# A change to a kernel

A Trainium2 kernel in raw Bass. Each change is traced through the code before it is run; then its result is given, and at the end why.

## The inputs

From the reference program:

~~~python
D_MODEL = 1024
BATCH = 1
SEQ = 1024
DEPTH = 2
GRID_W = 64
CTX_LEN = 256
N_MIXERS = 4
EPS = 1e-6
ROPE_THETA = 10000.0
BLOCK = 128
N_FOURIER_GROUPS = 4
FOURIER_GROUP = D_MODEL // N_FOURIER_GROUPS
CONV_WIDTH = 3
MLA_HEADS = 16
MLA_Q_RANK = 256
MLA_KV_RANK = 128
MLA_NOPE = 128
MLA_ROPE = 64
MLA_V = 128
MLA_SCALE = (MLA_NOPE + MLA_ROPE) ** -0.5
GQA_Q_HEADS = 16
GQA_KV_HEADS = 4
GQA_GROUP = GQA_Q_HEADS // GQA_KV_HEADS
GQA_HEAD_DIM = 64
GQA_SCALE = GQA_HEAD_DIM ** -0.5
WINDOW = 128
N_EXPERTS = 16
N_EXPERT_GROUPS = 4
EXPERTS_PER_GROUP = N_EXPERTS // N_EXPERT_GROUPS
TOP_K = 2
EXPERT_FF = 256
N_FOURIER_LAYERS = (DEPTH + 3) // N_MIXERS
N_CONV_LAYERS = (DEPTH + 2) // N_MIXERS
N_MLA_LAYERS = (DEPTH + 1) // N_MIXERS
N_GQA_LAYERS = DEPTH // N_MIXERS
kernel_name = "hybrid_interleaved_diffusion_backbone"
~~~

The reference program's inputs, by name, type and shape:

~~~text
x: float32 [1, 1024, 1024]
c: float32 [1, 1024]
ctx: float32 [1, 256, 1024]
c_ctx: float32 [1024]
w_ada: float32 [2, 1024, 6144]
b_ada: float32 [2, 6144]
norm_mix: float32 [2, 1024]
norm_ffn: float32 [2, 1024]
fourier_w_out: float32 [1, 1024, 1024]
conv_w_in: float32 [1, 1024, 3072]
conv_w: float32 [1, 3, 1024]
conv_w_out: float32 [1, 1024, 1024]
mla_w_in: float32 [0, 1024, 448]
mla_q_norm: float32 [0, 256]
mla_kv_norm: float32 [0, 128]
mla_w_uq: float32 [0, 256, 3072]
mla_w_ukv: float32 [0, 128, 4096]
mla_q_gain: float32 [0, 192]
mla_k_gain: float32 [0, 192]
mla_w_out: float32 [0, 2048, 1024]
gqa_w_in: float32 [0, 1024, 1536]
gqa_q_gain: float32 [0, 64]
gqa_k_gain: float32 [0, 64]
gqa_sink: float32 [0, 16]
gqa_w_out: float32 [0, 1024, 1024]
router_w: float32 [1024, 16]
router_bias: float32 [16]
moe_w_gate: float32 [2, 16, 1024, 256]
moe_w_up: float32 [2, 16, 1024, 256]
moe_w_down: float32 [2, 16, 256, 1024]
~~~

## The kernel

This version passes the check below. Parts that the changes do not touch are left out, as marked.

~~~python
import numpy as np
from contextlib import ExitStack
import concourse.bass as bass
from concourse import mybir
P = 128
SEQ, D = 1024, 1024
NT = SEQ // P
NC = D // P
BANK = 512
GROUPS, GROUP = 4, 256
EXPERTS, EGROUPS, PER_GROUP, TOP = 16, 4, 4, 2
FF = 256
PAIRS = SEQ * TOP
MAX_SLOTS = (PAIRS + EXPERTS * (P - 1)) // P
# ... lines 15 to 18 left out
TILES = [(1, 2), (257, 2), (513, 2), (769, 2), (2, 4), (514, 4), (4, 8), (0, 8)]
# ... lines 20 to 22 left out
def dft_tables():
    n = np.arange(512)[:, None]
    def pos(rows, k):
        a = 2 * np.pi * ((n[:rows] * k[None, :]) % SEQ) / SEQ
        t = np.concatenate([np.cos(a), np.sin(a)], 1) / np.sqrt(SEQ * GROUP)
        return t.reshape(rows // P, P, -1).transpose(1, 0, 2).reshape(P, -1)
    j = np.arange(256)
    parts = [pos(512, 2 * j + 1), pos(256, 4 * j[:128] + 2), pos(128, 8 * j[:128] + 4), pos(128, 8 * j[:128])]
    d = np.arange(P)[:, None]
    for parity in range(2):
        a = 2 * np.pi * ((d * (2 * j[None, :128] + parity)) % GROUP) / GROUP
# ... lines 34 to 41 stand in the diff
    t[:, C_IDENT:C_IDENT + P] = np.eye(P)
    t[:, C_ONES:C_ONES + P] = 1
    t[:, C_LOWER:C_LOWER + P] = i[:, None] < i[None, :]
    t[:, C_ROW:C_ROW + P] = i
    t[:, C_PRIO:C_PRIO + PER_GROUP] = PER_GROUP - np.arange(PER_GROUP)
# ... lines 47 to 53 stand in the diff
             router_w, router_bias, moe_w_gate, moe_w_up, moe_w_down, tables, constants, out):
    f32, f32r, i32, u32 = mybir.dt.float32, mybir.dt.float32r, mybir.dt.int32, mybir.dt.uint32
    ALU, ACT, X_AXIS = mybir.AluOpType, mybir.ActivationFunctionType, mybir.AxisListType.X
    top = ExitStack()
    ds = bass.ds
    def sem(name):
        return top.enter_context(nc.semaphore(name))
# ... lines 61 to 65 left out
    class Region:
        def __init__(self, start):
            self.at = start
        def put(self, name, shape, dt=f32):
            t = nc.alloc_sbuf_tensor_at(name, shape, dt, offset=self.at)
            self.at += (width(shape) + 31) // 32 * 32
            return t
    x_rows, out_rows = x[0], out[0]
# ... lines 74 to 76 left out
    X = keep.put("X", [P, NT, D])
# ... lines 78 to 80 left out
    K = keep.put("K", [P, N_CONST])
    ident, ones, lower = (K[:, a:a + P] for a in (C_IDENT, C_ONES, C_LOWER))
    RW = keep.put("RW", [P, NC, EXPERTS])
# ... lines 84 to 86 left out
    SC = keep.put("SC", [P, NC])
    NM = keep.put("NM", [P, 2, NC])
    AC = keep.put("AC", [P, 3, NC])
    SHS = keep.put("SHS", [P, 2, GROUPS])
    SS, VAR, SD, RS, RT = (keep.put(n, [P, NT]) for n in ("SS", "VAR", "SD", "RS", "RT"))
    TOKI = keep.put("TOKI", [P, MAX_SLOTS], u32)
    WOF = keep.put("WOF", [P, MAX_SLOTS])
    SEID = keep.put("SEID", [P, MAX_SLOTS + 1], i32)
    POSI = keep.put("POSI", [P, TOP, NT], u32)
    SQ = keep.put("SQ", [P, D])
    ada_at = keep.at
    ACC = keep.put("ACC", [P, ADA])
    WA = [keep.put(f"WA{i}", [P, NC, ADA_BLOCK]) for i in range(2)]
    fourier_at = keep.at
    phase = keep.at
# ... lines 102 to 114 left out
    EF = [r.put(f"EF{i}", [P, 2, 2, N_FREQ]) for i in range(2)]
# ... lines 116 to 120 left out
    FT = Region(fourier_at).put("FT", [P, NC, SEQ])
    WF = Region(fold_at).put("WF", [P, NC, D])
    VS = Region(ada_at - width(SQ.shape)).put("VS", [P, 2, N_FOLD])
    ST = Region(ada_at - width(SQ.shape)).put("ST", [EXPERTS, SEQ])
    r = Region(phase)
    WGU = [r.put(f"WGU{i}", [P, NC, 2 * FF]) for i in range(2)]
    WD = [r.put(f"WD{i}", [P, FF // P, D]) for i in range(2)]
    XG = [r.put(f"XG{i}", [P, D]) for i in range(2)]
    XT = [r.put(f"XT{i}", [P, NC, P]) for i in range(2)]
    YO = [r.put(f"YO{i}", [P, D]) for i in range(2)]
    HE = [r.put(f"HE{i}", [P, FF]) for i in range(2)]
    HET = [r.put(f"HET{i}", [P, FF // P, P]) for i in range(2)]
    SG = r.put("SG", [P, FF])
    NF0 = Region(tables_at).put("NF0", [P, D])
    r = Region(ada_at)
    H = [r.put(f"H{i}", [P, D]) for i in range(4)]
    HTM = [r.put(f"HTM{i}", [P, NC, P]) for i in range(2)]
    r = Region(phase)
    SMALL = r.put("SMALL", [P, 24, NT, EXPERTS])
    TINY = r.put("TINY", [P, 24, 40])
# ... lines 141 to 147 stand in the diff
    zt_at = r.at
    ZT = r.put("ZT", [P, NC, SEQ])
    u_at = r.at
    U = r.put("U", [P, SEQ + 2])
    assert r.at <= base + width(arena.shape) - 32, (r.at - base, width(arena.shape))
    NF = Region(u_at).put("NF", [P, D])
    rows_at = base + width(X.shape) + 2 * width(XS[0].shape)
    r = Region(rows_at)
    WINL = [r.put(f"WINL{i}", [P, NC, P], f32r) for i in range(2)]
    WINH = [r.put(f"WINH{i}", [P, NC, P], f32r) for i in range(2)]
    r = Region(rows_at)
    WINR = [r.put(f"WINR{i}", [P, NC, P]) for i in range(2)]
# ... lines 160 to 162 left out
    HTF = [r.put(f"HTF{i}", [P, SEQ]) for i in range(2)]
# ... lines 164 to 167 left out
    r = Region(phase)
    WOL, WOH = r.put("WOL", [P, NC, D], f32r), r.put("WOH", [P, NC, D], f32r)
    r = Region(ada_at + width(ACC.shape))
    ZH = [r.put(f"ZH{i}", [P, NC, P], f32r) for i in range(2)]
    ZL = [r.put(f"ZL{i}", [P, NC, P], f32r) for i in range(2)]
    PS = top.enter_context(nc.psum_tensor("PS", [P, 8, BANK], f32))
# ... lines 174 to 180 stand in the diff
    wf_in = [sem(f"wf_in{i}") for i in range(GROUPS)]
    wout_in = [sem(f"wout_in{i}") for i in range(4)]
    x_in = [sem(f"x_in{i}") for i in range(4)]
    res_in = [sem(f"res_in{i}") for i in range(NT)]
    wa_in = [sem(f"wa_in{i}") for i in range(4)]
    win_in = [sem(f"win_in{i}") for i in range(2)]
    h_stored = [sem(f"h_stored{i}") for i in range(4)]
# ... lines 188 to 204 stand in the diff
    PAIR_LOOPS = (MAX_SLOTS - 3) // 2
    PARTS = (1, 2, 0)
    NORMS = ((0, 1, 2, 3), (4, 5), (6,), (7,))
    ADA_MIXER = 2 * D // ADA_BLOCK
    ADA_EARLY = ADA_MIXER // 4
    ADA_LOADS = ADA_EARLY + (N_ADA - ADA_MIXER) // 2
    WA_ALL = [WA[0][:], WA[1][:], WAE[:, 0], WAE[:, 1]]
    ALWAYS = PAIRS // P // 2
    SLOTS_OF = [(MAX_SLOTS + 1) // 2, MAX_SLOTS // 2]
    def ada_columns(layer, b):
        return w_ada[layer].rearrange("(p k) n -> p k n", k=NC)[:, :, ds(b * ADA_BLOCK, ADA_BLOCK)]
# ... lines 216 to 227 stand in the diff
    def _(sp):
        sp.dma_start(K[:], constants).then_inc(consts_in, 16)
# ... lines 230 to 234 left out
        for b in range(ADA_MIXER):
            if b >= 4:
                sp.wait_ge(wa_used, b - 3)
            load_ada(sp, 0, b, b % 4)
        for par in range(2):
            sp.wait_ge(wa_used, ADA_MIXER - 3 + par)
            load_ada(sp, 0, ADA_MIXER + par, par)
        with sp.Fori(ADA_MIXER // 2 + 1, N_ADA // 2) as i:
# ... lines 243 to 250 stand in the diff
            for j, w in enumerate((moe_w_gate, moe_w_up)):
                src = w[layer].rearrange("e d f -> (e d) f")[ds(e * D, D), :].rearrange("(c p) f -> p c f", p=P)
                sp.dma_start(WGU[par][:, :, j * FF:(j + 1) * FF], src).then_inc(wgu_in[par], 16)
# ... lines 254 to 261 stand in the diff
            e1 = expert_of(s + 1) if load1 else None
            if load2:
                sp.wait_ge(gu_mm, s + (b + 1))
                load_gate_up(layer, e2, par)
            if load1:
# ... lines 267 to 282 stand in the diff
            slot(layer, 0, 0, first=True)
            def pair(i):
                for k in range(2):
                    slot(layer, 2 * i + (1 + k), 1 - k)
            def skip_pair(i):
                for par in range(2):
                    n = layer * SLOTS_OF[par]
                    sp.wait_ge(wgu_in[par], i * 32 + (2 - par + n) * 32)
# ... lines 291 to 298 stand in the diff
                with sp.Else():
                    skip_pair(i)
            if layer == 0:
                with sp.Fori(0, ADA_MIXER // 2) as i:
                    for k in range(2):
                        slot(layer, 2 * i + (1 + k), 1 - k)
                        sp.wait_ge(wa_used, 2 * i + (N_ADA + k - 1))
                        load_ada(sp, 1, 2 * i + k, k)
            with sp.Fori(0 if layer else ADA_MIXER // 2, ALWAYS) as i:
                pair(i)
            with sp.Fori(ALWAYS, PAIR_LOOPS) as i:
# ... lines 310 to 323 stand in the diff
                    sp.dma_start(WINR[par][:], src).then_inc(win_in[par], 16)
                def load_ada_pair(j):
                    for k in range(2):
# ... lines 327 to 336 stand in the diff
                    sp.wait_ge(cin_mm, n + 2)
                    load_win(1, PARTS[n], (n + 1) % 2)
                with sp.Fori(1, NC // 2) as i:
                    for k in range(2):
                        for n in range(3):
                            sp.wait_ge(cin_mm, 6 * i + (3 * k + n - 1))
                            sp.sem_inc(win_free, 1)
# ... lines 344 to 347 left out
                sp.wait_ge(cin_mm, 3 * NC)
                for q in range(4):
# ... lines 350 to 359 stand in the diff
            pool.memset(ACC[:], 0.0).then_inc(acc_clear, 1)
# ... lines 361 to 374 stand in the diff
            used = slots_used(pool)
            gather(layer, 0, 0)
# ... lines 377 to 400 stand in the diff
        def link(ins):
            count[0] += 1
            ins.then_inc(act_step, 1)
            act.wait_ge(act_step, count[0])
# ... lines 405 to 419 left out
        def root(tiles=range(NT)):
# ... lines 421 to 438 left out
        def pt_scale(g):
            act.wait_ge(pt_dve, 2 * g + 1)
            nc.scalar.activation(PT[:, 2 * g], PT[:, 2 * g], ACT.Copy,
                                 scale=AC[:, 1, 2 * g:2 * g + 1]).then_inc(pt_scaled, 1)
# ... lines 443 to 464 left out
        for ch in range(4, NC):
            mix_evac(ch)
        act.wait_ge(ef_ready, GROUPS)
        for m, (first, step) in enumerate(TILES):
# ... lines 469 to 477 left out
        for layer in range(2):
# ... lines 479 to 522 left out
            def slot(s, par, more=True):
                b = layer * MAX_SLOTS
                act.wait_ge(gu_mm, s + (b + 1))
                act.wait_ge(he_ready, s + b)
                nc.scalar.activation(SG[:], bank(2)[:, 0:FF], ACT.Silu).then_inc(silu_g, 1)
                if more:
                    xt_evac(s + 1, 1 - par)
# ... lines 530 to 540 left out
            used = slots_used(act)
            done = layer * MAX_SLOTS + 2
            with act.Fori(ALWAYS, PAIR_LOOPS) as i:
# ... lines 544 to 546 left out
                with act.Else():
                    act.wait_ge(xt_act, 2 * i + done)
                    for sig in (silu_g, xt_act):
                        act.sem_inc(sig, 2)
            with act.If(used > 2 * PAIR_LOOPS):
                slot(MAX_SLOTS - 2, 1)
                slot(MAX_SLOTS - 1, 0, more=False)
            with act.Else():
                act.wait_ge(xt_act, 2 * PAIR_LOOPS + done)
                act.sem_inc(silu_g, 2)
                act.sem_inc(xt_act, 1)
# ... lines 558 to 580 stand in the diff
                    for half in range(2):
                        nc.scalar.activation(CB[half][:], bank(3 * half), ACT.Copy).then_inc(cb_ready, 1)
                def b_gate(j, read):
                    act.wait_ge(cin_mm, 3 * j + 3)
                    if read is not None:
                        act.wait_ge(z_ready, read)
# ... lines 587 to 594 stand in the diff
                high(2, 0, 2, 1)
                high(3, 1, 2, 2)
                b_gate(0, None)
                high(4, 0, 3, 3)
                c_gate(1)
                high(5, 1, 3, 4)
# ... lines 601 to 623 left out
    def _(dve):
        V = nc.vector
        count = [0]
        def link(ins):
            count[0] += 1
            ins.then_inc(dve_step, 1)
            dve.wait_ge(dve_step, count[0])
        norms = {"squares": 0, "roots": 0}
        def rstd(tiles=range(NT)):
# ... lines 633 to 656 left out
        def ada_block(dst, par, loads, step_at):
            dve.wait_ge(wa_in[par], loads * 16)
            for k in range(NC):
                ins = V.scalar_tensor_tensor(out=dst, in0=WA_ALL[par][:, k, :], scalar=SC[:, k:k + 1], in1=dst,
# ... lines 661 to 683 left out
        link(V.scalar_tensor_tensor(out=AC[:, 1, :], in0=bank(6)[:, NC:2 * NC], scalar=1.0, in1=NM[:, 0, :],
                                    op0=ALU.add, op1=ALU.mult))
# ... lines 686 to 717 left out
        for ch in range(4, NC):
# ... lines 719 to 735 left out
        for layer in range(2):
# ... lines 737 to 790 left out
            def tiny(i, n):
                return TINY[:, i, 0:n]
# ... lines 793 to 798 left out
            first, second, m1, m2 = t3(5), t3(6), t3(7), t3(8)
# ... lines 800 to 876 left out
            A = TOP * NT
            V.tensor_tensor(ROWHOT[:], row_f[:, :, None].to_broadcast([P, A, P]),
                            K[:, None, C_ROW:C_ROW + P].to_broadcast([P, A, P]), ALU.is_equal).then_inc(hot_ready, 1)
            link(V.tensor_tensor(SLOTHOT[:, :, 1, :], slot_f[:, :, None].to_broadcast([P, A, MAX_SLOTS]),
# ... lines 881 to 887 stand in the diff
                V.tensor_tensor(SLOTHOT[:, i * NT:(i + 1) * NT, 1, :], SLOTHOT[:, i * NT:(i + 1) * NT, 1, :],
# ... lines 889 to 895 stand in the diff
                dve.wait_ge(he_tr, s + (b + 1))
                V.tensor_copy(HET[par][:].rearrange("p f n -> p (f n)"), bank(3)[:, 0:FF]).then_inc(heT_ready, 1)
            def gated(s, par):
                dve.wait_ge(silu_g, s + (b + 1))
                V.tensor_tensor(HE[par][:], SG[:], bank(2)[:, FF:2 * FF], ALU.mult).then_inc(he_ready, 1)
# ... lines 901 to 910 stand in the diff
                s, par = 2 * i + (1 + k), 1 - k
# ... lines 912 to 918 stand in the diff
            for s in (1, 2):
# ... lines 920 to 926 stand in the diff
            def ada_of(i, k):
                if layer == 0:
                    ada_block(ACC[:, ds((2 * i + (k - 2)) * ADA_BLOCK, ADA_BLOCK)], k, i + ADA_LOADS,
                              (2 * i + (k - 2)) * (NC - 1) + count[0])
            def pair_if_used(i):
                with dve.If(used > 2 * i):
                    for k in range(2):
                        pair_slot(i, k)
                with dve.Else():
                    dve.wait_ge(yo_ready, 2 * i + b)
# ... lines 937 to 949 left out
            with dve.If(used > 2 * PAIR_LOOPS):
                for s in (MAX_SLOTS - 2, MAX_SLOTS - 1, MAX_SLOTS):
                    par = s % 2
                    heT_evac(s - 1, 1 - par)
                    if s < MAX_SLOTS:
# ... lines 955 to 961 stand in the diff
                dve.sem_inc(he_ready, 2)
                dve.sem_inc(xt_dve, 1)
                dve.sem_inc(yo_ready, 3)
            if layer == 0:
                dve.wait_ge(cols_mm, 2)
                link(V.tensor_copy(AC[:, 0, :], bank(6)[:, 0:NC]))
# ... lines 968 to 985 stand in the diff
                    dve.wait_ge(hT_high, ch + 1)
                    V.tensor_tensor(HTL[:, ch, :], HTF[ch % 2][:], HTH[:, ch, :].bitcast(f32),
                                    ALU.subtract).then_inc(hT_dve, 1)
                V.memset(U[:, 0:1], 0.0).then_inc(u_zero, 1)
                V.memset(U[:, SEQ + 1:SEQ + 2], 0.0).then_inc(u_zero, 1)
# ... lines 991 to 1000 stand in the diff
                        dve.wait_ge(cb_ready, 2 * j + (half + 1))
                        V.tensor_tensor(U[:, 1 + half * BANK:1 + (half + 1) * BANK], CB[half][:],
                                        bank(3 * half + 1), ALU.mult).then_inc(u_ready, 1)
                    dve.wait_ge(u_ready, 2 * j + 2)
                    at = j * per_block + b1
                    V.tensor_scalar(Z[:], U[:, 1:SEQ + 1], CW[:, 1, ds(j, 1)], None, ALU.mult).then_inc(dve_step, 1)
                    dve.wait_ge(dve_step, at + 1)
                    V.scalar_tensor_tensor(out=Z[:], in0=U[:, 0:SEQ], scalar=CW[:, 0, ds(j, 1)], in1=Z[:],
                                           op0=ALU.mult, op1=ALU.add).then_inc(dve_step, 1)
                    dve.wait_ge(dve_step, at + 2)
                    V.scalar_tensor_tensor(out=Z[:], in0=U[:, 2:SEQ + 2], scalar=CW[:, 2, ds(j, 1)], in1=Z[:],
                                           op0=ALU.mult, op1=ALU.add).then_inc(dve_step, 1)
                def gate(j):
# ... lines 1014 to 1016 left out
                    V.tensor_tensor(ZT[:, ds(j, 1), :].rearrange("p a n -> p (a n)"), Z[:], BB[:],
                                    ALU.mult).then_inc(z_ready, 1)
                    dve.wait_ge(z_ready, j + 1)
                    for k in range(2):
# ... lines 1021 to 1028 stand in the diff
                    taps(j)
                with dve.Fori(1, NC // 2) as i:
                    for k in range(2):
                        low(6 * i + 3 * k, k)
                        gate(2 * i + (k - 1))
                        low(6 * i + (3 * k + 1), 1 - k)
# ... lines 1035 to 1047 left out
    def _(pe):
        T = nc.tensor
        def columns():
            for j in range(2 * NC):
                ins = T.matmul(bank(6)[:, j:j + 1], ACC[:, j * P:(j + 1) * P], ones[:, 0:1], start=True, stop=True)
            ins.then_inc(cols_mm, 1)
        def row(piece, b):
            for h in range(2):
                ins = T.matmul(bank(b + h), ones, ACC[:, piece * D + h * BANK:piece * D + (h + 1) * BANK],
# ... lines 1057 to 1102 left out
        def fourier_out(m):
# ... lines 1104 to 1106 left out
            for ch in range(NC):
                if m == 0 and ch % 2 == 0:
                    pe.wait_ge(wf_in[ch // 2], 16)
                for h in range(2):
                    ins = T.matmul(bank(b + h), FT[:, ch, m * P:(m + 1) * P], WF[:, ch, h * BANK:(h + 1) * BANK],
# ... lines 1112 to 1137 left out
        for layer in range(2):
# ... lines 1139 to 1146 left out
            def hidden_transposed(m):
# ... lines 1148 to 1152 left out
                for ch in range(NC):
                    ins = T.transpose(bank(4, 2)[:, ch * P:(ch + 1) * P], H[m % 4][:, ch * P:(ch + 1) * P], ident)
# ... lines 1155 to 1167 left out
            for half in range(2):
                pe.wait_ge(scores_T, 2 * layer + half + 1)
                for m in range(4 * half, 4 * half + 4):
                    ins = T.transpose(bank(4)[:, m * EXPERTS:(m + 1) * EXPERTS], ST[:, m * P:(m + 1) * P],
# ... lines 1172 to 1178 left out
            for a in range(TOP * NT):
                ins = T.matmul(bank(5)[:, 0:2 * MAX_SLOTS], ROWHOT[:, a, :], SLOTHOT[:, a].rearrange("p k s -> p (k s)"),
                               start=a == 0, stop=a == TOP * NT - 1)
            ins.then_inc(table_mm, 1)
            def transposes(s, par, nth):
                pe.wait_ge(gathered[layer][par], nth * 16)
                for ch in range(NC):
                    ins = T.transpose(bank(0, 2)[:, ch * P:(ch + 1) * P], XG[par][:, ch * P:(ch + 1) * P], ident)
                ins.then_inc(xt_tr, 1)
            def gate_up(s, par, nth):
# ... lines 1189 to 1191 left out
                for ch in range(NC):
                    ins = T.matmul(bank(2), XT[par][:, ch, :], WGU[par][:, ch, :], start=ch == 0, stop=ch == NC - 1)
                ins.then_inc(gu_mm, 1)
            def hidden_transposes(s, par):
                for f in range(FF // P):
                    ins = T.transpose(bank(3)[:, f * P:(f + 1) * P], HE[par][:, f * P:(f + 1) * P], ident)
                ins.then_inc(he_tr, 1)
            def down(s, par, nth):
                pe.wait_ge(heT_ready, s + (b0 + 1))
                pe.wait_ge(wd_in[par], nth * 16 + layer * SLOTS_OF[par] * 16)
                for h in range(2):
                    for f in range(FF // P):
                        ins = T.matmul(bank(4 + h), HET[par][:, f, :], WD[par][:, f, h * BANK:(h + 1) * BANK],
                                       start=f == 0, stop=f == FF // P - 1)
                ins.then_inc(yd_mm, 1)
            def slot(s, par, nth, prev_nth, next_nth, more=True, last=False):
                pe.wait_ge(he_ready, s + b0)
                if not last:
                    gate_up(s, par, nth)
                hidden_transposes(s - 1, 1 - par)
                if more:
                    transposes(s + 1, 1 - par, next_nth)
                pe.wait_ge(yo_ready, s + (b0 - 1))
                down(s - 1, 1 - par, prev_nth)
# ... lines 1216 to 1228 left out
            used = slots_used(pe)
# ... lines 1230 to 1242 left out
            with pe.Else():
                pe.wait_ge(yd_mm, 2 * n + b0)
                pe.sem_inc(xt_tr, 1)
                pe.sem_inc(gu_mm, 2)
                pe.sem_inc(he_tr, 3)
                pe.sem_inc(yd_mm, 3)
# ... lines 1249 to 1270 stand in the diff
                            T.matmul(bank(b), WINH[par][:, ch, :], HTL[:, ch, cols], start=False, stop=False)
                        for half in range(2):
# ... lines 1273 to 1278 stand in the diff
                        cin(3 * j + idx, (j + idx) % 2, idx, 2 if j else None)
                with pe.Fori(1, NC // 2) as i:
# ... lines 1281 to 1283 left out
                pe.wait_ge(wa_used, 2 * N_ADA)
# ... lines 1285 to 1311 left out
~~~

## The check

Each version is built for the chip and then run in the instruction-level simulator with its race detector on. The run must end, and the outputs must be finite and agree with the reference within bounds. A version can fail by a data race, a semaphore race, a deadlock, NaN or inf, wrong values, a read of memory that it has not written, or a refusal by the build. The simulator fills memory that was never written with NaN and refuses most reads of bytes that still belong to an earlier tile.

## Change 1, to the kernel above

~~~diff
--- before.py
+++ after.py
@@ -34,8 +34,9 @@
         parts += [np.cos(a), np.sin(a), -np.sin(a)]
     return np.concatenate(parts, 1).astype(np.float32)
 C_IDENT, C_ONES, C_LOWER, C_ROW = 0, 128, 256, 384
-C_PRIO, C_TRI, C_STEP, C_TOKEN, C_SLOT = 512, 516, 772, 780, 788
-N_CONST = 788 + 40
+C_PRIO, C_TRI, C_STEP, C_TOKEN, C_SLOT = 512, 516, 772, 780, 796
+C_SPARE = C_SLOT + 40
+N_CONST = C_SPARE + 1
 def shape_constants():
     t = np.zeros((P, N_CONST), np.float32)
     i = np.arange(P)
@@ -47,7 +48,10 @@
     e = np.arange(EXPERTS)
     t[:, C_TRI:C_TRI + EXPERTS ** 2] = (e[None, :] < e[:, None]).reshape(-1)
     t[:, C_STEP:C_STEP + NT] = P * np.arange(NT)
-    t[:, C_TOKEN:C_TOKEN + NT] = i[:, None] + P * np.arange(NT)
+    for m, (first, step) in enumerate(TILES):
+        t[:, C_TOKEN + m] = first + step * i + 1
+        t[:, C_TOKEN + NT + m] = m * P + i + 1
+    t[:, C_SPARE] = SEQ + i + 1
     t[:, C_SLOT:C_SLOT + 40] = np.arange(40)
     return t
 def backbone(nc, x, c, w_ada, b_ada, norm_mix, norm_ffn, fourier_w_out, conv_w_in, conv_w, conv_w_out,
@@ -141,7 +145,6 @@
     ROWHOT = r.put("ROWHOT", [P, TOP * NT, P])
     SLOTHOT = r.put("SLOTHOT", [P, TOP * NT, 2, MAX_SLOTS])
     assert r.at <= base + width(arena.shape) - 32, (r.at - base, width(arena.shape))
-    CG = [Region(phase + 4096 * i).put(f"CG{i}", [P, D]) for i in range(8)]
     r = Region(phase)
     HTH = r.put("HTH", [P, NC, SEQ], f32r)
     HTL = r.put("HTL", [P, NC, SEQ], f32r)
@@ -174,7 +177,7 @@
     def bank(i, n=1):
         return PS[:, i:i + n, :].rearrange("p b n -> p (b n)")
     h_dram = [nc.dram_tensor(f"h_dram{i}", [SEQ, D], f32, kind="Internal").ap() for i in range(2)]
-    y_dram = [nc.dram_tensor(f"y_dram{i}", [MAX_SLOTS * P, D], f32, kind="Internal").ap() for i in range(2)]
+    x_dram = [nc.dram_tensor(f"x_dram{i}", [SEQ + P, D], f32, kind="Internal").ap() for i in range(2)]
     consts_in, small_in, c_in, tables_in = sem("consts_in"), sem("small_in"), sem("c_in"), sem("tables_in")
     bias_in, norm_row_in, out_done = (
         sem(n) for n in ("bias_in", "norm_row_in", "out_done"))
@@ -188,17 +191,18 @@
     gathered = [[sem(f"gathered{layer}_{i}") for i in range(2)] for layer in range(2)]
     wgu_in = [sem(f"wgu_in{i}") for i in range(2)]
     wd_in = [sem(f"wd_in{i}") for i in range(2)]
-    y_stored = [sem(f"y_stored{i}") for i in range(2)]
-    cg_in = [sem(f"cg_in{i}") for i in range(8)]
-    (y_filled, scores_T, pt_scaled, rs_ready, scaled, acc_clear, wa_used, silu_c, sq_done, var_ready, sd_ready, folds, cols_mm, cols_ready, step1_mm, pt_act,
+    x_stored = [sem(f"x_stored{i}") for i in range(2)]
+    y_scattered = [sem(f"y_scattered{i}") for i in range(2)]
+    x_back = [sem(f"x_back{i}") for i in range(NT)]
+    (y_added, moe_done, scores_T, pt_scaled, rs_ready, scaled, acc_clear, wa_used, silu_c, sq_done, var_ready, sd_ready, folds, cols_mm, cols_ready, step1_mm, pt_act,
      pt_dve, ef_ready, step2_mm, vs_ready, ft_act, ft_dve, rows_mm, row_evac, y_mm, x_ready, h_ready, h_tr,
      hT_ready, router_mm, scores_tr, mask_ready, rank_mm, hot_ready, table_mm, routed, xt_tr, xt_act, xt_dve,
-     gu_mm, silu_g, he_ready, he_tr, heT_ready, yd_mm, yo_ready, added, xn2_ready, conv_tr, hT_act,
+     gu_mm, silu_g, he_ready, he_tr, heT_ready, yd_mm, yo_ready, xn2_ready, conv_tr, hT_act,
      win_free, wout_high, wout_low, z_high, z_low, win_high, win_low, hT_high, hT_dve, cin_mm, cb_ready, bb_ready, u_ready, z_ready, u_zero) = (
-        sem(n) for n in ("y_filled scores_T pt_scaled rs_ready scaled acc_clear wa_used silu_c sq_done var_ready sd_ready folds cols_mm cols_ready step1_mm "
+        sem(n) for n in ("y_added moe_done scores_T pt_scaled rs_ready scaled acc_clear wa_used silu_c sq_done var_ready sd_ready folds cols_mm cols_ready step1_mm "
                          "pt_act pt_dve ef_ready step2_mm vs_ready ft_act ft_dve rows_mm row_evac y_mm x_ready "
                          "h_ready h_tr hT_ready router_mm scores_tr mask_ready rank_mm hot_ready table_mm routed "
-                         "xt_tr xt_act xt_dve gu_mm silu_g he_ready he_tr heT_ready yd_mm yo_ready added "
+                         "xt_tr xt_act xt_dve gu_mm silu_g he_ready he_tr heT_ready yd_mm yo_ready "
                          "xn2_ready conv_tr hT_act win_free wout_high wout_low z_high z_low win_high win_low hT_high hT_dve cin_mm cb_ready bb_ready u_ready z_ready u_zero").split())
     act_step, dve_step = sem("act_step"), sem("dve_step")
     block = top.enter_context(nc.Block())
@@ -216,12 +220,13 @@
     def load_ada(sp, layer, b, par):
         sp.dma_start(WA_ALL[par], ada_columns(layer, b)).then_inc(wa_in[par], 16)
     def tile_of(t, m):
-        first, step = TILES[m]
-        return t[:, :, first:first + (P - 1) * step + 1:step]
-    def fill_unused(sp, layer):
-        rows = y_dram[layer].rearrange("s (c n) -> s c n", n=P)
-        with sp.Fori(PAIRS // P, MAX_SLOTS) as s:
-            sp.dma_start(rows[ds(s * P, P), :, :], ones[:, None, :].to_broadcast([P, NC, P])).then_inc(y_filled, 16)
+        return t[:, :, m * P:(m + 1) * P]
+    def rows_of(t, layer, m):
+        first, step = (m * P, 1) if layer else TILES[m]
+        return t[ds(first, P, step=step), :]
+    def fill_spare_rows(pool, layer):
+        rows = x_dram[layer].rearrange("s (c n) -> s c n", n=P)
+        pool.dma_start(rows[SEQ:SEQ + P, :, :], ones[:, None, :].to_broadcast([P, NC, P])).then_inc(x_stored[layer], 16)
     def slots_used(engine):
         return engine.value_load(SEID[0:1, MAX_SLOTS:MAX_SLOTS + 1], min_val=PAIRS // P, max_val=MAX_SLOTS)
     @block.sync
@@ -243,8 +248,6 @@
             for par in range(2):
                 sp.wait_ge(wa_used, 2 * i + par - 1)
                 load_ada(sp, 0, 2 * i + par, par)
-        sp.wait_ge(consts_in, 16)
-        fill_unused(sp, 0)
         def expert_of(s):
             return sp.value_load(SEID[0:1, ds(s, 1)], min_val=0, max_val=EXPERTS - 1)
         def load_gate_up(layer, e, par):
@@ -254,8 +257,6 @@
         def load_down(layer, e, par):
             src = moe_w_down[layer].rearrange("e f d -> (e f) d")[ds(e * FF, FF), :].rearrange("(f p) d -> p f d", p=P)
             sp.dma_start(WD[par][:], src).then_inc(wd_in[par], 16)
-        def store_y(layer, s, par):
-            sp.dma_start(y_dram[layer][ds(s * P, P), :], YO[par][:]).then_inc(y_stored[par], 16)
         def slot(layer, s, par, first=False, load2=True, load1=True):
             b = layer * MAX_SLOTS
             e2 = expert_of(s + 2) if load2 else None
@@ -267,16 +268,12 @@
                 if not first:
                     sp.wait_ge(yd_mm, s + b)
                 load_down(layer, e1, 1 - par)
-            if not first:
-                sp.wait_ge(yo_ready, s + b)
-                store_y(layer, s - 1, 1 - par)
         for layer in range(2):
             for m in range(NT):
                 sp.wait_ge(h_ready, layer * NT + m + 1)
-                sp.dma_start(h_dram[layer][m * P:(m + 1) * P, :], H[m % 4][:]).then_inc(h_stored[m % 4], 16)
+                sp.dma_start(rows_of(h_dram[layer], layer, m), H[m % 4][:]).then_inc(h_stored[m % 4], 16)
             sp.wait_ge(routed, layer + 1)
             used = slots_used(sp)
-            sp.wait_ge(y_filled, 16 * (MAX_SLOTS - PAIRS // P) * (layer + 1))
             load_gate_up(layer, expert_of(0), 0)
             load_gate_up(layer, expert_of(1), 1)
             load_down(layer, expert_of(0), 0)
@@ -291,8 +288,6 @@
                     sp.sem_inc(wgu_in[par], 32)
                     sp.wait_ge(wd_in[par], i * 16 + (1 + n) * 16)
                     sp.sem_inc(wd_in[par], 16)
-                    sp.wait_ge(y_stored[par], i * 16 + n * 16)
-                    sp.sem_inc(y_stored[par], 16)
             def pair_if_used(i):
                 with sp.If(used > 2 * i):
                     pair(i)
@@ -310,14 +305,9 @@
                 pair_if_used(i)
             with sp.If(used > 2 * PAIR_LOOPS):
                 slot(layer, MAX_SLOTS - 2, 1, load2=False)
-                slot(layer, MAX_SLOTS - 1, 0, load2=False, load1=False)
-                slot(layer, MAX_SLOTS, 1, load2=False, load1=False)
             with sp.Else():
                 sp.wait_ge(wd_in[0], (PAIR_LOOPS + 1 + layer * SLOTS_OF[0]) * 16)
                 sp.sem_inc(wd_in[0], 16)
-                for par in range(2):
-                    sp.wait_ge(y_stored[par], (PAIR_LOOPS + layer * SLOTS_OF[par]) * 16)
-                    sp.sem_inc(y_stored[par], 16 * (SLOTS_OF[par] - PAIR_LOOPS))
             if layer == 0:
                 def load_win(j, part, par):
                     src = conv_w_in[0].rearrange("(c p) (s n) -> p c s n", p=P, s=3)[:, :, part, ds(j * P, P)]
@@ -327,10 +317,11 @@
                         sp.wait_ge(wa_used, 2 * j + (N_ADA + ADA_MIXER + k - 1))
                         load_ada(sp, 1, 2 * j + (ADA_MIXER + k), k)
                 load_ada_pair(0)
-                sp.wait_ge(added, 2 * NT - 4)
+                sp.wait_ge(moe_done, 1)
+                for m in range(NT):
+                    sp.dma_start(X[:, m, :], x_dram[0][m * P:(m + 1) * P, :]).then_inc(x_back[m], 16)
                 load_win(0, PARTS[0], 0)
                 load_win(0, PARTS[1], 1)
-                fill_unused(sp, 1)
                 sp.wait_ge(cin_mm, 1)
                 load_win(0, PARTS[2], 0)
                 for n in range(3):
@@ -350,10 +341,10 @@
                     sp.dma_start(WOR[:, 2 * q:2 * q + 2, :],
                                  conv_w_out[0, 2 * q * P:2 * (q + 1) * P, :].rearrange("(j p) n -> p j n", p=P)
                                  ).then_inc(wout_in[q], 16)
-        for m, (first, step) in enumerate(TILES):
-            sp.wait_ge(added, 2 * NT + 2 * (m + 1))
-            sp.dma_start(out_rows[ds(first, P, step=step), :], X[:, m, :]).then_inc(out_done, 16)
-        sp.wait_ge(out_done, 16 * NT)
+        sp.wait_ge(moe_done, 2)
+        sp.dma_start(out_rows.rearrange("(p r) d -> p (r d)", p=P),
+                     x_dram[1][0:SEQ, :].rearrange("(p r) d -> p (r d)", p=P)).then_inc(out_done, 16)
+        sp.wait_ge(out_done, 16)
     @block.gpsimd
     def _(pool):
         def bias_row(layer):
@@ -361,14 +352,31 @@
             pool.wait_ge(acc_clear, layer + 1)
             pool.dma_start(ACC[0:1, :], b_ada[layer:layer + 1, :]).then_inc(bias_in, 16)
         bias_row(0)
+        pool.wait_ge(consts_in, 16)
+        for layer in range(2):
+            fill_spare_rows(pool, layer)
         def gather(layer, s, par):
             pool.indirect_dma_start(out=XG[par][:], out_offset=None, in_=h_dram[layer],
-                                    in_offset=bass.IndirectOffsetOnAxis(ap=TOKI[:, s:s + 1], axis=0)
+                                    in_offset=bass.IndirectOffsetOnAxis(ap=TOKI[:, s:s + 1], axis=0),
+                                    bounds_check=SEQ - 1, oob_is_err=False
                                     ).then_inc(gathered[layer][par], 16)
-        def slot(layer, s, par):
-            pool.wait_ge(xt_tr, s + (layer * MAX_SLOTS + 1))
-            gather(layer, s + 2, par)
+        def scatter(layer, s):
+            pool.wait_ge(yo_ready, s + (layer * MAX_SLOTS + 1))
+            if s:
+                pool.wait_ge(y_scattered[layer], 16 * s)
+                pool.sem_inc(y_added, 1)
+            pool.indirect_dma_start(out=x_dram[layer], out_offset=bass.IndirectOffsetOnAxis(ap=TOKI[:, s:s + 1], axis=0),
+                                    in_=YO[s % 2][:], in_offset=None, compute_op=ALU.add
+                                    ).then_inc(y_scattered[layer], 16)
+        def slot(layer, s):
+            if s < MAX_SLOTS - 2:
+                pool.wait_ge(xt_tr, s + (layer * MAX_SLOTS + 1))
+                gather(layer, s + 2, s % 2)
+            scatter(layer, s)
         for layer in range(2):
+            for m in range(NT):
+                pool.wait_ge(x_ready, layer * NT + m + 1)
+                pool.dma_start(rows_of(x_dram[layer], layer, m), X[:, m, :]).then_inc(x_stored[layer], 16)
             for i in range(4):
                 pool.wait_ge(h_stored[i], 32 * (layer + 1))
             pool.wait_ge(routed, layer + 1)
@@ -377,24 +385,27 @@
             gather(layer, 1, 1)
             if layer == 0:
                 bias_row(1)
-            for i in range(PAIR_LOOPS + 1):
-                slots = range(2 * i, min(2 * i + 2, MAX_SLOTS - 2))
+            pool.wait_ge(x_stored[layer], 16 * (NT + 1))
+            for i in range(PAIR_LOOPS):
                 if i < ALWAYS:
-                    for s in slots:
-                        slot(layer, s, s % 2)
+                    slot(layer, 2 * i)
+                    slot(layer, 2 * i + 1)
                     continue
                 with pool.If(used > 2 * i):
-                    for s in slots:
-                        slot(layer, s, s % 2)
-            for par in range(2):
-                pool.wait_ge(y_stored[par], 16 * SLOTS_OF[par] * (layer + 1))
-            for q in range(TOP * NT):
-                n = layer * TOP * NT + q
-                if q >= 8:
-                    pool.wait_ge(added, n - 7)
-                pool.indirect_dma_start(out=CG[q % 8][:], out_offset=None, in_=y_dram[layer],
-                                        in_offset=bass.IndirectOffsetOnAxis(ap=POSI[:, q % 2, q // 2:q // 2 + 1], axis=0)
-                                        ).then_inc(cg_in[q % 8], 16)
+                    slot(layer, 2 * i)
+                    slot(layer, 2 * i + 1)
+                with pool.Else():
+                    pool.wait_ge(y_added, 2 * i + (layer * MAX_SLOTS - 1))
+                    pool.sem_inc(y_added, 2)
+            with pool.If(used > 2 * PAIR_LOOPS):
+                for s in range(2 * PAIR_LOOPS, MAX_SLOTS):
+                    slot(layer, s)
+                pool.wait_ge(y_scattered[layer], 16 * MAX_SLOTS)
+            with pool.Else():
+                pool.wait_ge(y_scattered[layer], (used + (used & 1)) * 16)
+                pool.sem_inc(y_added, MAX_SLOTS - 2 * PAIR_LOOPS)
+            pool.sem_inc(y_added, 1)
+            pool.sem_inc(moe_done, 1)
     @block.scalar
     def _(act):
         count = [0]
@@ -558,23 +569,22 @@
             if layer == 0:
                 for tiles in NORMS:
                     for m in tiles:
-                        act.wait_ge(added, 2 * (m + 1))
+                        act.wait_ge(x_back[m], 16)
                         squares(X[:, m, :], m)
                     root(tiles)
-                for ch in range(NC):
-                    act.wait_ge(conv_tr, ch + 1)
-                    if ch >= 2:
-                        act.wait_ge(hT_dve, ch - 1)
-                    src = bank(2 * (ch % 2), 2)
-                    for a, n, tok, step in ((0, 4 * P, 1, 2), (4 * P, 2 * P, 2, 4), (6 * P, P, 4, 8), (7 * P, P, 0, 8)):
-                        ins = nc.scalar.activation(HTF[ch % 2][:, tok:SEQ:step], src[:, a:a + n], ACT.Identity,
-                                                   scale=AC[:, 1, ch:ch + 1], bias=AC[:, 0, ch:ch + 1])
-                    ins.then_inc(hT_act, 1)
                 def high(n, par, loads, used):
                     if used is not None:
                         act.wait_ge(cin_mm, used)
                     act.wait_ge(win_in[par], loads * 16)
                     nc.scalar.activation(WINH[par][:], WINR[par][:], ACT.Copy).then_inc(win_high, 1)
+                high(0, 0, 1, None)
+                high(1, 1, 1, None)
+                for ch in range(NC):
+                    act.wait_ge(conv_tr, ch + 1)
+                    if ch >= 2:
+                        act.wait_ge(hT_dve, ch - 1)
+                    nc.scalar.activation(HTF[ch % 2][:], bank(6 - 2 * (ch % 2), 2), ACT.Identity,
+                                         scale=AC[:, 1, ch:ch + 1], bias=AC[:, 0, ch:ch + 1]).then_inc(hT_act, 1)
                 def c_gate(j):
                     act.wait_ge(cin_mm, 3 * j + 1)
                     act.wait_ge(u_ready, 2 * j)
@@ -587,8 +597,6 @@
                     for half in range(2):
                         nc.scalar.activation(BB[:, half * BANK:(half + 1) * BANK], bank(3 * half + 2),
                                              ACT.Copy).then_inc(bb_ready, 1)
-                high(0, 0, 1, None)
-                high(1, 1, 1, None)
                 act.wait_ge(cin_mm, 1)
                 for half in range(2):
                     nc.scalar.activation(CB[half][:], bank(3 * half), ACT.Copy).then_inc(cb_ready, 1)
@@ -881,7 +889,7 @@
                                  K[:, None, C_SLOT:C_SLOT + MAX_SLOTS].to_broadcast([P, A, MAX_SLOTS]), ALU.is_equal))
             for i in range(TOP):
                 V.tensor_tensor(SLOTHOT[:, i * NT:(i + 1) * NT, 0, :], SLOTHOT[:, i * NT:(i + 1) * NT, 1, :],
-                                K[:, C_TOKEN:C_TOKEN + NT][:, :, None].to_broadcast([P, NT, MAX_SLOTS]),
+                                K[:, C_TOKEN + n0:C_TOKEN + n0 + NT][:, :, None].to_broadcast([P, NT, MAX_SLOTS]),
                                 ALU.mult).then_inc(hot_ready, 1)
             dve.wait_ge(hot_ready, 5 * layer + 3)
             for i in range(TOP):
@@ -889,7 +897,10 @@
                                 tiny(8 + i, NT)[:, :, None].to_broadcast([P, NT, MAX_SLOTS]),
                                 ALU.mult).then_inc(hot_ready, 1)
             dve.wait_ge(table_mm, layer + 1)
-            link(V.tensor_copy(TOKI[:], bank(5)[:, 0:MAX_SLOTS]))
+            spare = tiny(22, MAX_SLOTS)
+            link(V.tensor_scalar(spare, bank(5)[:, 0:MAX_SLOTS], 0.0, K[:, C_SPARE:C_SPARE + 1], ALU.is_equal, ALU.mult))
+            link(V.scalar_tensor_tensor(out=TOKI[:], in0=bank(5)[:, 0:MAX_SLOTS], scalar=-1.0, in1=spare,
+                                        op0=ALU.add, op1=ALU.add))
             V.tensor_copy(WOF[:], bank(5)[:, MAX_SLOTS:2 * MAX_SLOTS]).then_inc(routed, 1)
             b = layer * MAX_SLOTS
             def heT_evac(s, par):
@@ -901,10 +912,10 @@
             def xt_evac(s, par):
                 dve.wait_ge(xt_tr, s + (b + 1))
                 V.tensor_copy(XT[par][:, 4:8, :].rearrange("p c n -> p (c n)"), bank(1)).then_inc(xt_dve, 1)
-            def y_evac(s, par, stored, never_stored=False):
+            def y_evac(s, par, free=True):
                 dve.wait_ge(yd_mm, s + (b + 1))
-                if not never_stored:
-                    dve.wait_ge(y_stored[par], stored * 16 + layer * SLOTS_OF[par] * 16)
+                if free:
+                    dve.wait_ge(y_added, s + (b - 1))
                 V.scalar_tensor_tensor(out=YO[par][:], in0=bank(4, 2), scalar=WOF[:, ds(s, 1)], in1=G2,
                                        op0=ALU.mult, op1=ALU.mult).then_inc(yo_ready, 1)
             def pair_slot(i, k):
@@ -912,7 +923,7 @@
                 heT_evac(s - 1, 1 - par)
                 gated(s, par)
                 xt_evac(s + 1, 1 - par)
-                y_evac(s - 1, 1 - par, i)
+                y_evac(s - 1, 1 - par)
             xt_evac(0, 0)
             gated(0, 0)
             xt_evac(1, 1)
@@ -920,7 +931,7 @@
                 heT_evac(s - 1, 1 - s % 2)
                 gated(s, s % 2)
                 xt_evac(s + 1, 1 - s % 2)
-                y_evac(s - 1, 1 - s % 2, 0, never_stored=layer == 0)
+                y_evac(s - 1, 1 - s % 2, free=False)
             used = slots_used(dve)
             if layer == 0:
                 dve.wait_ge(bias_in, 32)
@@ -955,7 +966,7 @@
                         gated(s, par)
                     if s + 1 < MAX_SLOTS:
                         xt_evac(s + 1, 1 - par)
-                    y_evac(s - 1, 1 - par, (s - 1) // 2)
+                    y_evac(s - 1, 1 - par)
             with dve.Else():
                 dve.wait_ge(yo_ready, 2 * PAIR_LOOPS + b)
                 dve.sem_inc(heT_ready, 3)
@@ -968,18 +979,17 @@
                 V.scalar_tensor_tensor(out=AC[:, 1, :], in0=bank(6)[:, NC:2 * NC], scalar=1.0, in1=NM[:, 1, :],
                                        op0=ALU.add, op1=ALU.mult).then_inc(cols_ready, 1)
                 dve.wait_ge(cols_ready, 2)
-            for tiles in NORMS:
-                for q in range(2 * tiles[0], 2 * tiles[-1] + 2):
-                    n = layer * TOP * NT + q
-                    dve.wait_ge(cg_in[q % 8], 16 * (2 * layer + q // 8 + 1))
-                    if q % 2:
-                        dve.wait_ge(added, n)
-                    V.tensor_tensor(X[:, q // 2, :], X[:, q // 2, :], CG[q % 8][:], ALU.add).then_inc(added, 1)
-                if layer == 0:
+            if layer == 0:
+                for tiles in NORMS:
                     rstd(tiles)
                     for m in tiles:
+                        dve.wait_ge(x_back[m], 16)
                         V.tensor_scalar(XN2[:, m, :], X[:, m, :], RS[:, m:m + 1], None, ALU.mult).then_inc(xn2_ready, 1)
-            if layer == 0:
+                def low(n, par):
+                    dve.wait_ge(win_high, n + 1)
+                    V.tensor_tensor(WINL[par][:], WINR[par][:], WINH[par][:].bitcast(f32),
+                                    ALU.subtract).then_inc(win_low, 1)
+                low(0, 0)
                 for ch in range(NC):
                     dve.wait_ge(hT_act, ch + 1)
                     V.tensor_copy(HTH[:, ch, :], HTF[ch % 2][:]).then_inc(hT_high, 1)
@@ -991,10 +1001,6 @@
                 dve.wait_ge(u_zero, 2)
                 b1 = count[0]
                 per_block = 3 + 2 * (NC - 1)
-                def low(n, par):
-                    dve.wait_ge(win_high, n + 1)
-                    V.tensor_tensor(WINL[par][:], WINR[par][:], WINH[par][:].bitcast(f32),
-                                    ALU.subtract).then_inc(win_low, 1)
                 def taps(j):
                     dve.wait_ge(cin_mm, 3 * j + 2)
                     for half in range(2):
@@ -1021,8 +1027,8 @@
                         ada_block(ACC[:, ds((2 * j + (ADA_MIXER + k)) * ADA_BLOCK, ADA_BLOCK)], k,
                                   j + (ADA_LOADS + ADA_MIXER // 2 + 1), j * per_block + (3 + k * (NC - 1) + b1))
                 for j in range(2):
-                    low(3 * j, j)
                     if j:
+                        low(3 * j, j)
                         gate(0)
                     low(3 * j + 1, 1 - j)
                     low(3 * j + 2, j)
@@ -1249,22 +1255,24 @@
             if layer == 0:
                 pe.wait_ge(wa_used, N_ADA + ADA_MIXER)
                 columns()
+                pe.wait_ge(cols_ready, 2)
                 pe.wait_ge(xn2_ready, NT)
-                for ch in range(NC):
+                def conv_transposes(ch):
                     if ch >= 2:
                         pe.wait_ge(hT_act, ch - 1)
-                        pe.wait_ge(hT_dve, ch - 1)
                     for m in range(NT):
-                        ins = T.transpose(bank(2 * (ch % 2), 2)[:, m * P:(m + 1) * P],
+                        ins = T.transpose(bank(6 - 2 * (ch % 2), 2)[:, m * P:(m + 1) * P],
                                           XN2[:, m, ch * P:(ch + 1) * P], ident)
                     ins.then_inc(conv_tr, 1)
-                pe.wait_ge(hT_act, NC)
-                pe.wait_ge(hT_dve, NC)
+                conv_transposes(0)
+                conv_transposes(1)
                 def cin(n, par, idx, read):
                     pe.wait_ge(win_low, n + 1)
                     if read is not None:
                         pe.wait_ge((cb_ready, u_ready, bb_ready)[idx], read)
                     for ch in range(NC):
+                        if isinstance(n, int) and n == 0:
+                            pe.wait_ge(hT_dve, ch + 1)
                         for half in range(2):
                             b, cols = 3 * half + idx, slice(half * BANK, (half + 1) * BANK)
                             T.matmul(bank(b), WINH[par][:, ch, :], HTH[:, ch, cols], start=ch == 0, stop=False)
@@ -1273,6 +1281,8 @@
                             b, cols = 3 * half + idx, slice(half * BANK, (half + 1) * BANK)
                             ins = T.matmul(bank(b), WINL[par][:, ch, :], HTH[:, ch, cols], start=False,
                                            stop=ch == NC - 1)
+                        if isinstance(n, int) and n == 0 and ch + 2 < NC:
+                            conv_transposes(ch + 2)
                     ins.then_inc(cin_mm, 1)
                 for j in range(2):
                     for idx in range(3):
~~~

### Trace

1. Hunks in order.
 - Constants: C_SLOT moves 788→796, C_SPARE is 836, N_CONST 828→837. C_TOKEN becomes two 8-column tables biased by 1.
 - CG buffers go. y_dram becomes x_dram [1152, 1024].
 - Semaphores: out go y_filled, y_stored×2, cg_in×8, added. In come x_stored×2, y_scattered×2, x_back×8, y_added, moe_done.
 - Helpers: tile_of is contiguous; rows_of and fill_spare_rows are new.
 - SP: fill and y stores go; x_back loads come; the output is one DRAM copy.
 - Pool: spare fill, x stores, bounded gathers, accumulating scatters, skip increments.
 - ACT: natural-order HTF evacuation from banks 6/7 and 4/5; `high(0)`, `high(1)` move earlier.
 - DVE: TOKI with spare rows, y_evac on y_added, combine removed, `low(0)` moved earlier.
 - PE: conv_transposes interleaved into cin(0).

2. Constants. Columns 780..787 hold layer 0 tokens + 1 through TILES, 788..795 natural tokens + 1, 796..835 slots, 836 SEQ + i + 1. K grows from 3312 to 3348 bytes, 32 bytes after rounding. The full arena total is not printed. The reader uses `C_TOKEN + n0`; n0 is set on an unprinted line, so its value cannot be confirmed. Both the table layout and rows_of fit layer * NT.

3. Semaphores: 12 names go and 14 come, against the 256 on the core, of which some are reserved. The full count, from the printed declarations, is 124.

4. TOKI. For an occupied row the table sum is token + 1, so `(x == 0) * spare` is 0 and x − 1 gives the token. For an empty row, 0 − 1 + (1024 + i + 1) = 1024 + i. Both ops go through link, so the second reads a finished spare; 31 columns fit in 40. Are indices within one scatter unique? The Trainium skill's DMA page says a duplicate in an accumulating scatter loses an addend. One slot belongs to one expert, a token's two choices differ, and empty rows get distinct 1024 + i. The largest index is 1151, inside 1152 rows.

5. Gather of empty rows. `bounds_check=SEQ - 1, oob_is_err=False` leaves those XG rows as they were. Are the bytes then unwritten? XG0 starts at phase + 32768 + 16384 = phase + 49152. Fourier buffers (FT, WF, tables) used this arena earlier, but fold_at and tables_at are unprinted, so coverage is likely rather than proven. Finite stale rows reach only their own output row, WOF there is 0, and the sum lands in a spare row never copied out. In layer 1 HTL, at phase + 32768 for 32 KiB, has covered XG. Doubt remains for first use only.

6. x_dram before scattering. Fill gives 16 and eight tile stores give 128; `pool.wait_ge(x_stored[layer], 16 * (NT + 1))` asks for all 144. Fill reads ones after `consts_in`. Layer 0 tiles use TILES rows, and layer 1 tiles, reloaded naturally, use contiguous rows. h_dram uses the same rows_of, so token numbers agree.

7. Scatter ordering. Two accumulates may hit one token row in different slots. Scatter s waits `y_scattered >= 16 * s`, where only s scatters have been issued, so each lands whole before the next reads. No lost update follows.

8. y_added, with MAX_SLOTS 31, PAIR_LOOPS 14, ALWAYS 8. Scatter s raises it to s after scatter s−1 landed. y_evac(2) in layer 0 waits 1: scatter 0 is done and YO[0] is free. y_evac(15) waits 14: scatter 13 is done. y_evac(30) waits 29. Slots 0 and 1 wait nothing; in layer 1 they come after DVE's x_back waits, which follow moe_done.

9. Skipped pairs. With used = 16, y_added is 15 after pair 7. At i = 8 Else waits 15 and adds 2; i = 13 ends at 27; the final Else adds 3, then 1, giving 31. With used = 17, 18 slots run; i = 9 waits 17; the final wait is (17 + 1) * 16 = 288, matching 18 scatters. With all 31 running, 30 + 1 is 31. Layer 1's y_evac(2) waits 32 = 31 + 1. All increments come from Pool in order, so no foreign increment meets a wait.

10. Can Pool and PE lock? Pool slot s issues gather s+2, then waits for evacuation s. That needs down(s) in PE slot s+1, whose transposes need gather s+2, already issued. Gather s+3 follows scatter s and is needed only in PE slot s+2. DVE's evacuation s needs scatter s−2, confirmed when Pool enters scatter s−1, whose input evacuation is earlier. The chain advances. The last gather is at s = 28 for slot 30, as before.

11. X reload. moe_done comes after the last scatter wait, which itself follows the x_stored wait, so X has been read. ACT and DVE each wait `x_back[m]` for 16 before touching X[:, m].

12. SP's removed waits: y_filled, y_stored and yo_ready guarded only deleted stores. wd_in and wgu_in skips stay. load_win now waits moe_done, which implies every scatter finished.

13. Conv PSUM. Even ch use banks 6/7, odd ch 4/5, and cin(0) uses 0 and 3. columns() wrote bank 6; `pe.wait_ge(cols_ready, 2)` holds the transposes until DVE has read it. Transpose 2 waits hT_act 1, evacuation of ch 0. cin(1) writes banks 1 and 4: could bank 4 still be read by ACT? cin(0) at ch 7 waited hT_dve 8, which follows every evacuation.

14. Conv progress. low(0) needs high(0), which needs win_in; both stand before their ch loops. cin(0) at ch 0 waits hT_dve 1, which needs conv_transposes(0), issued earlier. At ch 5 it issues transposes 7 after hT_act 6; ch 7 then waits hT_dve 8. HTF reuse keeps `hT_dve, ch - 1` on ACT. DVE skips low(0) at j = 0 and runs low(3) at j = 1, so win_low counts stay in order.

15. Earlier `high(0)`: WINR[0] shares WINL[0]'s address, so low works elementwise in place as before. WINH begins at rows_at + 8192. Does XN2, still being transposed, share it? XN2's placement is unprinted. HTF is also placed after unprinted lines, but the earlier high(0) did not wait for the last HTF reads, which makes an overlap there unlikely.

16. Order of values. XN2, HTF, ZT and tile_of are all natural in layer 1, and out copies rows 0..1023 after `moe_done` 2, when layer 1's final scatter has landed.

17. No fault follows from printed lines. The riskiest new access is the accumulating scatter into shared token rows, closed by `pool.wait_ge(y_scattered[layer], 16 * s)`. What remains is stale XG rows at first use, hidden overlap of WINH with XN2, and n0. A pass is the forecast.

Verdict before the run: it passes the check (chance of passing: 75 in 100).

### Result

The version passed the check. It also gave the right result on a Trainium2 chip.

## Why change 1 passed

A near version deadlocked:

~~~text
DeadlockException: Deadlock detected!
simulate(): machine quiescent with 17 timeline(s) still parked — deadlock:
  core 0 I-1613: parked on SemWait { wait: SyncWait { sync_type: semaphore, id: 183, ant_name: Some("x_ready"), wait_mode: sem_ge_imm, wait_value: Some(9), wait_reg: None }, receive_overhead_ns: 8 }
  core 0 I-2312: parked on SemWait { wait: SyncWait { sync_type: semaphore, id: 205, ant_name: Some("conv_tr"), wait_mode: sem_ge_imm, wait_value: Some(3), wait_reg: None }, receive_overhead_ns: 4 }
[cut]
~~~

From that version to this one (the hunks that bear on the fault; 2 others are left out):

~~~diff
--- before.py
+++ after.py
@@ -573,4 +573,11 @@
                         squares(X[:, m, :], m)
                     root(tiles)
+                def high(n, par, loads, used):
+                    if used is not None:
+                        act.wait_ge(cin_mm, used)
+                    act.wait_ge(win_in[par], loads * 16)
+                    nc.scalar.activation(WINH[par][:], WINR[par][:], ACT.Copy).then_inc(win_high, 1)
+                high(0, 0, 1, None)
+                high(1, 1, 1, None)
                 for ch in range(NC):
                     act.wait_ge(conv_tr, ch + 1)
@@ -596,6 +598,4 @@
                         nc.scalar.activation(BB[:, half * BANK:(half + 1) * BANK], bank(3 * half + 2),
                                              ACT.Copy).then_inc(bb_ready, 1)
-                high(0, 0, 1, None)
-                high(1, 1, 1, None)
                 act.wait_ge(cin_mm, 1)
                 for half in range(2):
@@ -986,4 +986,9 @@
                         dve.wait_ge(x_back[m], 16)
                         V.tensor_scalar(XN2[:, m, :], X[:, m, :], RS[:, m:m + 1], None, ALU.mult).then_inc(xn2_ready, 1)
+                def low(n, par):
+                    dve.wait_ge(win_high, n + 1)
+                    V.tensor_tensor(WINL[par][:], WINR[par][:], WINH[par][:].bitcast(f32),
+                                    ALU.subtract).then_inc(win_low, 1)
+                low(0, 0)
                 for ch in range(NC):
                     dve.wait_ge(hT_act, ch + 1)
@@ -1027,6 +1028,6 @@
                                   j + (ADA_LOADS + ADA_MIXER // 2 + 1), j * per_block + (3 + k * (NC - 1) + b1))
                 for j in range(2):
-                    low(3 * j, j)
                     if j:
+                        low(3 * j, j)
                         gate(0)
                     low(3 * j + 1, 1 - j)
~~~

The riskiest place is the interleaving in PE's `cin(0)`. It begins with `pe.wait_ge(win_low, n + 1)`, that is 1, and only inside its chunk loop issues `conv_transposes(ch + 2)`; just chunks 0 and 1 are transposed earlier. ACT's chunk loop needs `conv_tr` 3 at ch = 2, and DVE's needs `hT_act` 3. So the work behind `win_low` 1 must precede both of these waits. Here `high(0, 0, 1, None)` stands before ACT's loop and `low(0, 0)` before DVE's, and `high` needs only `win_in`, filled by SP after `moe_done`.

The near version had both calls after the loops. I-2312, parked on `conv_tr` 3, is ACT at ch = 2. The likely rest of the cycle, since the message is cut: PE waits for `win_low` 1, DVE for `hT_act` 3 before it reaches `low(0, 0)`, and ACT never reaches `high(0, 0, 1, None)`. I-1613, on `x_ready` 9, is Pool at layer 1's first x store, downstream. Moving only ACT's call would leave DVE blocking the same cycle (not run).

The rule comes from the code: each engine issues its own stream in order, so a wait cannot be met by an instruction behind a wait that it feeds. In the starting kernel all transposes were issued before `cin`.

The trace in hindsight. Step 14 decided it: "both stand before their ch loops" is what breaks the cycle, though it does not spell out that the chunk loops depend on `cin(0)` getting past `win_low` 1. The closing step named the scatter as riskiest; step 7's wait closes that soundly, but the near version's run points to the conv interleaving. The counts in steps 8 and 9 recompute: 15 + 12 + 3 + 1 = 31, and 18 scatters give 288. Steps 2, 5 and 15 leaned on left-out lines (`n0`, first contents of XG, placement of XN2 and HTF). The pass settles these for the simulator, and the right result on the chip for that run's values.

To carry over. When producer work is moved inside a consumer's loop, as `conv_transposes` into `cin`, check that everything the consumer waits for before that loop stands ahead of the other engines' waits on the moved work, on every engine in the chain.
